# A change to a kernel

A Trainium2 kernel in Tile for eight cores. Each change is traced through the code before it is run; then its result is given, and at the end why.

## The inputs

From the reference program:

~~~python
D_MODEL = 1024
BATCH = 1
SEQ = 512
DEPTH = 1
MIX_WIDTH = 512
FOX_HEAD_DIM = 64
FOX_HEADS = MIX_WIDTH // FOX_HEAD_DIM
FOX_BLOCK = 128
HGRN_KEY_DIM = 64
HGRN_HEADS = MIX_WIDTH // HGRN_KEY_DIM
HGRN_VAL_DIM = MIX_WIDTH // HGRN_HEADS
HGRN_CHUNK = 64
RWKV_HEAD_DIM = 64
RWKV_HEADS = MIX_WIDTH // RWKV_HEAD_DIM
RWKV_DECAY_RANK = 64
RWKV_ICLR_RANK = 64
RWKV_VRES_RANK = 32
RWKV_GATE_RANK = 128
RWKV_LN_EPS = 64e-5
N_BRANCH = 3
D_FF = 2816
CONV_WIDTH = 3
NORM_EPS = 1e-6
MASK_VALUE = -1e30
LOG_FLOOR = 1e-30
FOX_SIZES = (MIX_WIDTH, MIX_WIDTH, MIX_WIDTH, FOX_HEADS)
HGRN_SIZES = (MIX_WIDTH, MIX_WIDTH, MIX_WIDTH, MIX_WIDTH)
RWKV_SIZES = (MIX_WIDTH, MIX_WIDTH, MIX_WIDTH, RWKV_DECAY_RANK, RWKV_ICLR_RANK, RWKV_GATE_RANK)
GATE_SIZES = (D_MODEL, D_MODEL, D_MODEL)
GROUP_SIZES = (sum(FOX_SIZES), sum(HGRN_SIZES), sum(RWKV_SIZES), sum(GATE_SIZES))
N_IN = sum(GROUP_SIZES)
kernel_name = 'hybrid_fox_hgrn2_rwkv7_block'
_first_inputs = setup_float32
~~~

The reference program's inputs, by name, type and shape, before any split over the cores:

~~~text
x: bfloat16 [1, 512, 1024]
c: bfloat16 [1, 1024]
w_ada: bfloat16 [1, 1024, 6144]
b_ada: bfloat16 [1, 6144]
norm1_g: bfloat16 [1, 1024]
norm2_g: bfloat16 [1, 1024]
w_in: bfloat16 [1, 1024, 8456]
fox_b_f: bfloat16 [1, 8]
fox_q_gain: bfloat16 [1, 64]
fox_k_gain: bfloat16 [1, 64]
hgrn_lb: bfloat16 [1, 512]
hgrn_o_gain: bfloat16 [1, 64]
rwkv_mu: bfloat16 [1, 1792]
rwkv_w0: bfloat16 [1, 512]
rwkv_w2: bfloat16 [1, 64, 512]
rwkv_a0: bfloat16 [1, 512]
rwkv_a2: bfloat16 [1, 64, 512]
rwkv_g2: bfloat16 [1, 128, 512]
rwkv_k_k: bfloat16 [1, 512]
rwkv_k_a: bfloat16 [1, 512]
rwkv_r_k: bfloat16 [1, 8, 64]
rwkv_ln_w: bfloat16 [1, 512]
rwkv_ln_b: bfloat16 [1, 512]
rwkv_vres_down: bfloat16 [0, 1024, 32]
rwkv_vres_mu: bfloat16 [0, 32]
rwkv_v0: bfloat16 [0, 512]
rwkv_v2: bfloat16 [0, 32, 512]
w_branch: bfloat16 [1, 3, 512, 1024]
w_out: bfloat16 [1, 1024, 1024]
w_up: bfloat16 [1, 1024, 5632]
conv_w: bfloat16 [1, 3, 5632]
conv_b: bfloat16 [1, 5632]
w_down: bfloat16 [1, 2816, 1024]
~~~

## The kernel

This version passes the check below. Parts that the changes do not touch are left out, as marked.

~~~python
import numpy as np
import ml_dtypes
import concourse.bass as bass
from concourse import mybir
BF = mybir.dt.bfloat16
F32 = mybir.dt.float32
U16 = mybir.dt.uint16
AF = mybir.ActivationFunctionType
OP = mybir.AluOpType
AX = mybir.AxisListType
RG = [list(range(8))]
DECAY = float(np.exp(-0.5))
FOX0, HG0, RW0, GT0 = 0, 1544, 3592, 5384
def input_shard_spec():
    a = ("core_a", "core_b", "hbm")
    spec = {n: (None, a) for n in ("fox_b_f", "rwkv_w0", "rwkv_a0", "rwkv_k_k", "rwkv_k_a", "rwkv_ln_w", "rwkv_ln_b")}
    spec.update({n: (None, None, a) for n in ("rwkv_w2", "rwkv_a2", "rwkv_g2")})
    spec.update({"w_down": (None, a, None), "rwkv_r_k": (None, a, None)})
    return spec
def _tables():
    n = 128
    r = np.arange(n)[:, None]
    c = np.arange(n)[None, :]
    cols, off = [], {}
    def add(name, m):
        off[name] = sum(x.shape[1] for x in cols)
        cols.append(np.asarray(m, np.float32))
# ... lines 28 to 58 left out
def kernel(tc, ins, outs):
    nc = tc.nc
    out = outs[0]
    V, A, G, T, S = nc.vector, nc.scalar, nc.gpsimd, nc.tensor, nc.sync
    with tc.sbuf_pool(name="sb", bufs=1) as sb, tc.sbuf_pool(name="rw", bufs=1) as rwp, \
            tc.psum_pool(name="pp", bufs=1) as pp:
        cnt = [0]
        NB = {"rw1": 24, "rw2": 6, "sm": 24, "ty": 4, "pt": 2, "ss": 8}
        def st(shape, dt=BF, name=None, tag=None):
            cnt[0] += 1
            nm = (name or "t") + "_%d" % cnt[0]
            return sb.tile(shape, dt, name=nm, tag=tag or nm)
        def r1(shape, dt=BF, name="r1", tag=None):
            cnt[0] += 1
            by = int(np.prod(shape[1:])) * (4 if dt == F32 else 2)
            tag = tag or ("sm" if by <= 64 else ("rw1" if by <= 1024 else "rw2"))
            return rwp.tile(shape, dt, tag=tag, name=name + "_%d" % cnt[0], bufs=NB[tag])
        PT = {"pr": 3, "ph": 2, "pf": 2, "pg": 1}
        cyc = ["pr", "ph", "pr", "pf"]
        def ps(tag=None, shape=(128, 512), dt=F32):
            cnt[0] += 1
            if tag is None:
                tag = cyc[cnt[0] % 4]
            return pp.tile(list(shape), dt, tag=tag, name="ps_%d" % cnt[0], bufs=PT[tag])
        def mm(o, l, r, start=True, stop=True, skip=False):
            return T.matmul(o, l, r, start=start, stop=stop, skip_group_check=skip)
        NOSYNC = mybir.DependencyInfo(mybir.DependencyClass.NoSync, mybir.DependencyReason.DATA)
        phase = {"pre": None, "ops": []}
        def act_phase(name):
            pre = A.preload_act_table_set(name)
            for o in phase["ops"]:
                tc.add_manual_dep(pre.ins, o.ins.name, NOSYNC, reason="activation table order")
            phase["pre"], phase["ops"] = pre, []
        def act(o, i, f, **kw):
            ins = A.activation(o, i, f, **kw)
            if f not in (AF.Copy, AF.Identity, AF.Square):
                if phase["pre"] is not None:
                    tc.add_manual_dep(ins.ins, phase["pre"].ins.name, NOSYNC, reason="activation table order")
                phase["ops"].append(ins)
            return ins
        LNEXP, SIG, SILU = "natural_log_exp_and_others", "sigmoid_and_others", "silu_and_others"
        pid = S.partition_id()
# ... lines 101 to 109 left out
        NT = tabs.shape[1]
        tab = st([128, NT], name="tab")
        tdram = nc.inline_tensor(tabs, name="mixtab")
        def tb(name, w=128):
            return tab[:, off[name]: off[name] + w]
        with tc.manual_schedule(engines={mybir.EngineType.SP}):
            ccol = st([128, 8], name="ccol")
# ... lines 117 to 125 left out
            tc.add_manual_dep(ad.ins, xd.ins.name, NOSYNC, reason="x before weights")
            phase["ops"].append(xd)
            act_phase(LNEXP)
            G.dma_start(out=stg[0:8, :], in_=ins["norm1_g"][0].rearrange("(k p) -> k p", p=128))
            G.dma_start(out=stb[2:4, :], in_=ins["rwkv_mu"][0, 1536:1792].rearrange("(k p) -> k p", p=128))
            G.dma_start(out=stb[4:5, 0:64], in_=ins["rwkv_w0"][0:1, :])
            G.dma_start(out=stb[5:6, :].rearrange("p (a b) -> p a b", a=2),
                        in_=ins["rwkv_a0"][0:1, :].unsqueeze(1).broadcast_to([1, 2, 64]))
            G.dma_start(out=stb[6:7, 64:128], in_=ins["rwkv_k_k"][0:1, :])
            G.dma_start(out=stb[7:8, 64:128], in_=ins["rwkv_k_a"][0:1, :])
            win = ins["w_in"][0]
            def wslice(dst, base, w, dyn, split=1):
                for q in range(split):
                    n = 8 // split
                    rows = win[q * n * 128:(q + 1) * n * 128]
                    src = rows[:, bass.ds(pid * dyn + base, w)] if dyn else rows[:, base:base + w]
                    S.dma_start(out=dst[:, q * n:(q + 1) * n], in_=src.rearrange("(k p) n -> p k n", p=128))
            wD = st([128, 8, 256], name="wD")
            wQV = st([128, 8, 128], name="wQV")
            wKA = st([128, 2, 8, 256], name="wKA", tag="bigO")
            wK, wA = wKA[:, 0], wKA[:, 1, :, 0:128]
            wRK = st([128, 8, 128], name="wRK")
            wF = st([128, 8, 1], name="wF")
            wG = st([128, 8, 3, 128], name="wG", tag="bigG")
            wslice(wD, RW0 + 1536, 256, 0, 2)
            S.dma_start(out=stb[0:2, 0:64], in_=ins["rwkv_mu"][0, 0:1024].rearrange("(a b) -> a b", a=2)
                        [:, bass.ds(pid * 64, 64)])
            S.dma_start(out=stb[12:13, 64:128], in_=ins["rwkv_mu"][0:1, bass.ds(pid * 64 + 512, 64)])
            S.dma_start(out=stb[13:14, 64:128], in_=ins["rwkv_mu"][0:1, bass.ds(pid * 64 + 1024, 64)])
            for s in range(2):
                wslice(wRK[:, :, s * 64:(s + 1) * 64], RW0 + 512 * s, 64, 64, 2)
            wa2 = st([128, 128], name="wa2")
            g2 = st([128, 64], name="g2")
            S.dma_start(out=wa2[0:64, 0:64], in_=ins["rwkv_w2"][0])
            S.dma_start(out=wa2[64:128, 0:64], in_=ins["rwkv_a2"][0])
# ... lines 161 to 166 left out
            wslice(wK[:, :, 192:256], 1024, 64, 64, 2)
            S.dma_start(out=tab[:, off["mN"]:off["scan"]], in_=tdram[:, off["mN"]:off["scan"]])
            wslice(wA[:, :, 0:64], 0, 64, 64)
            wslice(wA[:, :, 64:128], 512, 64, 64)
# ... lines 171 to 176 left out
            bfc = st([128, 1], name="bfc")
            S.dma_start(out=bfc[:], in_=ins["fox_b_f"][0:1, :].broadcast_to([128, 1]))
            S.dma_start(out=stx[14:15, 0:64], in_=ins["rwkv_r_k"][0, 0:1, :])
            S.dma_start(out=tab[:, 128:off["mN"]], in_=tdram[:, 128:off["mN"]])
            rowb = st([128, 3, 64], name="rowb")
            S.dma_start(out=rowb[:, 0], in_=ins["hgrn_o_gain"][0:1, :].broadcast_to([128, 64]))
            S.dma_start(out=g2[:], in_=ins["rwkv_g2"][0])
            S.dma_start(out=rowb[:, 1], in_=ins["rwkv_ln_w"][0:1, :].broadcast_to([128, 64]))
            S.dma_start(out=rowb[:, 2], in_=ins["rwkv_ln_b"][0:1, :].broadcast_to([128, 64]))
            for b in range(3):
                wslice(wG[:, :, b], GT0 + 1024 * b, 128, 128)
            ada2 = st([128, 8, 512], name="ada2", tag="bigW")
            a2d = S.dma_start(out=ada2[:], in_=ins["w_ada"][0, :, bass.ds(pid * 512 + 2048, 512)]
                        .rearrange("(k p) n -> p k n", p=128))
        ident = tb("ident")
        cst = st([128, 8], F32, name="cst")
        V.memset(cst[:, 0:1], 1e-6)
        V.memset(cst[:, 1:2], 10.0 * float(np.log(2.0)))
        V.memset(cst[:, 2:3], 64e-5)
        def warm(rhs, n, tag="pf"):
            p = ps(tag)
            w = rhs.free_size() if hasattr(rhs, "free_size") else 512
            for _ in range(n):
                mm(p[:, 0:512], ones[:, 0:128], rhs)
# ... lines 201 to 211 left out
        V.tensor_copy(col[:], pst[:, 0:10])
        def mod_part(w, n, bias, tag="pf"):
            p = ps(tag)
            for q in range(n):
                for k in range(8):
                    mm(p[:, q:q + 1], w[:, k, q * 128:(q + 1) * 128], cond[:, k:k + 1], k == 0, k == 7)
            m = st([128, n], F32, name="mine")
            V.tensor_tensor(m[:], p[:, 0:n], bias, OP.add)
            return m
        def gather(dst, src, pat):
            with tc.collective(replica_groups=RG, shared_outs=[dst], sems=1) as cc:
                (recv,) = cc.sems
                inc = cc.remote_dma_broadcast_einops(dst, src, remote_sem=recv, **pat)
                cc.wait_inc(recv, inc, acquire=[dst])
# ... lines 226 to 235 left out
        ph = [ps("ph" if q == 3 else "pr", (128, 2, 512), BF) for q in range(4)]
# ... lines 237 to 253 left out
        for b in (1, 0, 2):
            src = ins["w_branch"][0, b].rearrange("(r f p) n -> f r p n", r=8, f=4, p=16)
            for f in range(4):
                d = S.dma_start(out=wb[:, b, f, :], in_=src[f])
                tc.add_manual_dep(d.ins, a2d.ins.name, NOSYNC, reason="load order")
# ... lines 259 to 272 left out
        for hh in range(2):
            for j in range(3):
# ... lines 275 to 277 left out
                S.dma_start(out=stc[hh * 12 + j * 4 + 3: hh * 12 + j * 4 + 4, 0:m],
                            in_=ins["conv_b"][0:1, bass.ds(pid * 352 + hh * 2816 + j * 128, m)])
        psb = ps("pf", (128, 1024), BF)
        T.transpose(psb[:, 0:32], stb[:], ident[0:32, 0:32])
        warm(xn[:, 3, 0:512], 6)
        cb = st([128, 32], F32, name="cb")
        cbi = V.tensor_copy(cb[:], psb[:, 0:32])
        tc.add_manual_dep(cbi.ins, hl_.ins.name, NOSYNC, reason="after the normalised input")
        V.tensor_copy(cb[64:128, 0:1], cb[64:128, 12:13])
        omc = st([128, 32], F32, name="omc")
        V.tensor_scalar(omc[:], cb[:], -1.0, 1.0, op0=OP.mult, op1=OP.add)
        chain = [None]
        def linked(first, last):
            if chain[0] is not None:
                tc.add_manual_dep(first.ins, chain[0].ins.name, NOSYNC, reason="projection order")
            chain[0] = last
        def proj(w, m, tag):
            p = ps(tag)
            ms = [mm(p[0:m, :], w(k), hT[:, k, :], k == 0, k == 7) for k in range(8)]
            linked(ms[0], ms[7])
            return p
        def shift_mix(p, m, ci, own=False):
            m = m if isinstance(m, slice) else slice(0, m)
            o = st([128, 512], name="mix") if own else r1([128, 512], name="mix")
            act(o[m], p[m, :], AF.Copy, scale=omc[m, ci:ci + 1])
            V.scalar_tensor_tensor(o[m, 1:512], p[m, 0:511], cb[m, ci:ci + 1], o[m, 1:512], OP.mult, OP.add)
            return o
        def bcn(ap, n):
            return ap.unsqueeze(1).broadcast_to([128, n, 128])
        mT2 = shift_mix(proj(lambda k: wD[:, k, 0:128], 128, "pr"), 128, 2)
        mT1 = shift_mix(proj(lambda k: wRK[:, k], 128, "pr"), 128, 0)
        ZN = st([128, 7, 4, 128], name="ZN")
        for l in range(7):
            G.tensor_copy(ZN[:, l], bcn(ident, 4))
        act_phase(SIG)
        lo = r1([128, 512], name="lo")
        act(lo[0:64], mT2[0:64], AF.Tanh)
        V.tensor_copy(lo[64:128], mT2[64:128])
        pz = ps("pr")
        mm(pz[0:64, :], wa2[0:64, 0:64], lo[0:64])
        pa = ps("pr")
        mm(pa[:], wa2[64:128, :], lo[64:128])
        sg = st([64, 8, 65], F32, name="sg", tag="sgx")
        V.memset(sg[:], 0.0)
        act(sg[:, :, 1:65], pz[0:64, :].rearrange("p (c t) -> p c t", c=8), AF.Sigmoid, bias=cb[0:64, 4:5])
        av = r1([128, 512], name="av")
        act(av[:], pa[:], AF.Sigmoid, bias=cb[:, 5:6])
        act_phase(LNEXP)
        def sigm(o, i, shape=(128, 512)):
            e = sb.tile(list(shape), F32, name="sge_%d" % cnt[0], tag="sge")
            cnt[0] += 1
            act(e[:], i, AF.Exp, scale=-1.0)
            G.tensor_scalar(e[:], e[:], 1e30, None, op0=OP.min)
            act(e[:], e[:], AF.Ln, bias=1.0)
            act(o, e[:], AF.Exp, scale=-1.0)
        kk0 = r1([64, 512], F32, name="kk0")
        V.tensor_scalar(kk0[:], mT1[64:128], cb[64:128, 6:7], None, op0=OP.mult)
        ksq = r1([64, 512], name="ksq")
        act(ksq[:], kk0[:], AF.Square)
        pn = ps("pr")
        mm(pn[0:64, :], ones[0:64, 0:64], ksq[:])
        tab_scan = tb("scan", 520)
        cc = st([64, 8, 65], F32, name="cc", tag="ccx")
        V.tensor_tensor_scan(cc[:].rearrange("p a b -> p (a b)"), tab_scan[0:64],
                             sg[:].rearrange("p a b -> p (a b)"), 0.0, OP.mult, OP.add)
        kn = r1([64, 512], F32, name="kn")
        V.tensor_scalar(kn[:], pn[0:64, :], 1e-24, None, op0=OP.max)
        act(kn[:], kn[:], AF.Ln, scale=float(2 ** 20))
        act(kn[:], kn[:], AF.Exp, scale=-0.5, bias=LN10[0:64])
        P = st([64, 8, 65], name="P")
        act(P[:], cc[:], AF.Exp, scale=-DECAY)
        Pi = r1([64, 8, 64], name="Pi")
        act(Pi[:], cc[:, :, 1:65], AF.Exp, scale=DECAY)
        PC32 = st([64, 8, 1], F32, name="PC32")
        act(PC32[:], cc[:, :, 64:65], AF.Exp, scale=-DECAY)
        tk = r1([128, 512], name="tk")
        V.tensor_scalar(tk[64:128], av[64:128], cb[64:128, 7:8], omc[64:128, 7:8], op0=OP.mult, op1=OP.add)
        kp = r1([64, 512], name="kp")
        V.tensor_tensor(kp[:], mT1[64:128], tk[64:128], OP.mult)
        kk = r1([64, 512], name="kk")
        V.tensor_tensor(kk[:], kk0[:], kn[:], OP.mult)
        kb = r1([64, 512], name="kb")
        V.tensor_tensor(kb[:], kk[:], av[0:64], OP.mult)
        v3 = lambda t: t[:].rearrange("p (c t) -> p c t", c=8)
        al, be, ka, rh, rk, beh, kah = [r1([64, 512], name=n) for n in ("al", "be", "ka", "rh", "rk", "beh", "kah")]
        V.tensor_tensor(v3(al), v3(kk), P[:, :, 0:64], OP.mult)
        V.tensor_tensor(v3(be), v3(kb), Pi[:], OP.mult)
        V.tensor_tensor(v3(ka), v3(kp), Pi[:], OP.mult)
        V.tensor_tensor(v3(rh), mT1[0:64].rearrange("p (c t) -> p c t", c=8), P[:, :, 1:65], OP.mult)
        G.tensor_tensor(v3(beh), v3(be), PC32[:].broadcast_to([64, 8, 64]), OP.mult)
        G.tensor_tensor(v3(kah), v3(ka), PC32[:].broadcast_to([64, 8, 64]), OP.mult)
        G.tensor_tensor(rk[:], mT1[0:64], kp[:], OP.mult)
        def tilemm(l, r):
            p = ps("pr", (128, 4, 128))
            for i in range(4):
                mm(p[:, i], l(i), r(i))
            return p
        sl = lambda t: (lambda i: t[:, i * 128:(i + 1) * 128])
        MT = r1([128, 4, 128], name="MT")
        act(MT[:], tilemm(sl(be), sl(al))[:], AF.Copy, scale=-1.0)
        Mn = r1([128, 4, 128], name="Mn")
        act(Mn[:], tilemm(sl(al), sl(be))[:], AF.Copy, scale=-1.0)
        Y0, T0 = ZN[:, 5], ZN[:, 6]
        V.copy_predicated(Y0, bcn(tb("mY1"), 4).bitcast(U16), MT[:])
        V.copy_predicated(T0, bcn(tb("mT1"), 4).bitcast(U16), Mn[:])
        pT4 = proj(lambda k: wQV[:, k], 128, "ph")
        mV = shift_mix(pT4, slice(64, 128), 13)
        qog = st([128, 512], F32, name="qog")
        for hf in range(2):
            V.tensor_copy(qog[hf * 64:hf * 64 + 64, 0:256], pT4[0:64, hf * 256:hf * 256 + 256])
        hV = st([128, 4, 64], name="hV")
        fV = st([128, 4, 64], name="fV")
        ftok = st([128, 4, 64], F32, name="ftok")
        ogv = qog[:, 256:512].rearrange("p (a b) -> p a b", a=4)
        for t2 in range(2):
            p = ps("ph" if t2 else "pf", (128, 2, 256))
            for j in range(2):
                i = t2 * 2 + j
# ... lines 396 to 398 left out
            V.tensor_copy(ogv[:, q], p[:, :, 128:192])
            V.tensor_copy(ftok[:, q], p[:, :, 0:64])
            V.tensor_copy(hV[:, q], p[:, :, 64:128])
            V.tensor_copy(fV[:, q], p[:, :, 192:256])
        psx = ps("pf", (128, 1024), BF)
        T.transpose(psx[:, 0:32], stx[:], ident[0:32, 0:32])
        cx = st([128, 32], F32, name="cx")
        V.tensor_copy(cx[:], psx[:, 0:32])
        qkg = st([128, 1], F32, name="qkg")
        V.tensor_scalar(qkg[0:64], cx[0:64, 12:13], 0.125, None, op0=OP.mult)
        V.tensor_copy(qkg[64:128], cx[64:128, 12:13])
        rkc = st([64, 1], name="rkc")
        V.tensor_copy(rkc[:], cx[0:64, 14:15])
        pT0 = proj(lambda k: wA[:, k], 128, "pf")
        qk32 = st([128, 512], F32, name="qk32")
        V.tensor_copy(qk32[:], pT0[:])
        pff = ps("pf")
        ms = [mm(pff[:, i:i + 1], hT[:, k, i * 128:(i + 1) * 128], wF[:, k], k == 0, k == 7)
              for i in range(4) for k in range(8)]
        linked(ms[0], ms[-1])
        zf = st([128, 4], F32, name="zf")
        V.tensor_scalar(zf[:], pff[:, 0:4], bfc[:], None, op0=OP.add)
        mT3 = shift_mix(proj(lambda k: wD[:, k, 128:256], 128, "pg"), 128, 3, True)
        glo = st([128, 512], name="glo")
        sigm(glo[:], mT3[:])
        b64 = lambda ap: ap.broadcast_to([128, 4, 64])
        NTm = r1([128, 4, 128], name="NTm")
        V.tensor_tensor(NTm[:], tilemm(sl(ka), sl(al))[:], bcn(tb("mN"), 4), OP.mult)
        def totok(src, name, rhs, b0=0):
            p = ps("pr", (128, 8, 64))
            for i in range(4):
                mm(p[:, i], src[b0:b0 + 64, i * 128:(i + 1) * 128], rhs)
            return p
        id64 = ident[0:64, 0:64]
        rV = r1([128, 4, 64], name="rV")
        A.copy(rV[:], totok(mV, "v", ident[64:128, 64:128], 64)[:, 0:4])
        rVc = r1([128, 4, 64], name="rVc")
        A.copy(rVc[:], totok(mV, "vc", tb("cen", 64)[64:128], 64)[:, 0:4])
        Rr = r1([128, 4, 128], name="Rr")
        act(Rr[:, :, 0:64], totok(al, "al", id64)[:, 0:4], AF.Copy, scale=-1.0)
        pNV = ps("pr", (128, 8, 64))
        for i in range(4):
            mm(pNV[:, i], NTm[:, i], rVc[:, i])
        act(Rr[:, :, 64:128], pNV[:, 0:4], AF.Copy, scale=-1.0)
        pbg = ps("pg", (128, 512))
        for i in range(4):
            mm(pbg[:, 256 + i:257 + i], rk[:, i * 128:(i + 1) * 128], rkc[:])
            mm(pbg[:, i * 64:(i + 1) * 64], glo[:, i * 128:(i + 1) * 128], g2[:])
        grw = st([128, 4, 64], F32, name="grw")
        A.copy(grw[:], pbg[:, 0:256].rearrange("p (a b) -> p a b", a=4))
        bon = r1([128, 4, 1], F32, name="bon")
        V.tensor_copy(bon[:], pbg[:, 256:260].unsqueeze(2))
        bv = st([128, 4, 64], F32, name="bv")
        G.tensor_tensor(bv[:], rV[:], b64(bon[:]), OP.mult)
        G.tensor_tensor(bv[:], bv[:], rowb[:, 2:3].broadcast_to([128, 4, 64]), OP.add)
        G.tensor_tensor(bv[:], bv[:], grw[:], OP.mult)
        gl = st([128, 4, 64], F32, name="gl")
        G.tensor_tensor(gl[:], grw[:], rowb[:, 1:2].broadcast_to([128, 4, 64]), OP.mult)
        gs = st([128, 3, 512], name="gs", tag="gsx")
        def gate_steps():
            for b in range(3):
                p = ps("pg")
                for k in range(8):
                    m_ = mm(p[:], wG[:, k, b], hT[:, k, :], k == 0, k == 7)
                    if k == 7:
                        sigm(gs[:, b], p[:])
                    yield m_
        gates = gate_steps()
        def fill(after, n):
            for m_ in [x for _, x in zip(range(n), gates)]:
                tc.add_manual_dep(m_.ins, after.ins.name, NOSYNC, reason="between the inversion's products")
        TY = []
        for hf in range(2):
            TY.append(([T0[:, hf * 2 + i] for i in range(2)], [Y0[:, hf * 2 + i] for i in range(2)]))
        for li, h in enumerate([2, 4, 8, 16, 32]):
            for hf in range(2):
                Tm, Y = TY[hf]
                p = ps("pr", (128, 4, 128))
                for i in range(2):
                    la = mm(p[:, i], MT[:, hf * 2 + i], Tm[i])
                fill(la, 1)
                Z = ZN[:, li, hf * 2:hf * 2 + 2]
                V.copy_predicated(Z, bcn(tb("rm%d" % h), 2).bitcast(U16), p[:, 0:2])
                p2 = ps("pr", (128, 4, 128))
                for i in range(2):
                    la = mm(p2[:, i], Z[:, i], Y[i])
                if h < 32:
                    for i in range(2):
                        la = mm(p2[:, 2 + i], Y[i], Z[:, i])
                fill(la, 2)
                ty = r1([128, 4, 128], name="ty", tag="ty")
                n = 4 if h < 32 else 2
                A.copy(ty[:, 0:n], p2[:, 0:n])
                TY[hf] = ([ty[:, 2], ty[:, 3]], [ty[:, 0], ty[:, 1]])
        RbT = r1([128, 4, 128], name="RbT")
        V.tensor_tensor(RbT[:], tilemm(sl(be), sl(rh))[:], bcn(tb("mR"), 4), OP.mult)
        RkT = r1([128, 4, 128], name="RkT")
        V.tensor_tensor(RkT[:], tilemm(sl(ka), sl(rh))[:], bcn(tb("mR"), 4), OP.mult)
        bt = r1([128, 4, 64], name="bt")
        A.copy(bt[:], totok(beh, "bt", id64)[:, 0:4])
        kt = r1([128, 4, 64], name="kt")
        A.copy(kt[:], totok(kah, "kt", id64)[:, 0:4])
        dgP = r1([64, 8, 64], name="dgP")
        G.tensor_tensor(dgP[:], ident[0:64, 0:64].unsqueeze(1).broadcast_to([64, 8, 64]),
                        PC32[:].broadcast_to([64, 8, 64]), OP.mult)
        pW = tilemm(lambda i: TY[i // 2][1][i % 2], lambda i: Rr[:, i])
        Wn = r1([128, 4, 128], name="Wn")
        A.copy(Wn[:], pW[:])
        pGT = [ps("pr", (64, 8, 64)) for _ in range(2)]
        GT = r1([64, 4, 2, 64], name="GT")
        Hs = r1([64, 4, 2, 64], F32, name="Hs")
        dgv = dgP[:].rearrange("p (i h) k -> p i h k", h=2)
        for hf in range(2):
            pr = slice(hf * 64, hf * 64 + 64)
            for i in range(4):
                mm(pGT[hf][:, i], Wn[pr, i, 0:64], bt[pr, i])
            for i in range(4):
                mm(pGT[hf][:, 4 + i], kt[pr, i], rVc[pr, i], True, False)
                mm(pGT[hf][:, 4 + i], bt[pr, i], Wn[pr, i, 64:128], False, True)
        V.tensor_tensor(GT[:, :, 0], pGT[0][:, 0:4], dgv[:, :, 0], OP.add)
        A.copy(Hs[:, :, 1], pGT[1][:, 4:8])
        V.tensor_tensor(GT[:, :, 1], pGT[1][:, 0:4], dgv[:, :, 1], OP.add)
        A.copy(Hs[:, :, 0], pGT[0][:, 4:8])
        pQ = ps("pr", (64, 4, 128))
        for i in range(4):
            mm(pQ[:, i], id64, rh[:, i * 128:(i + 1) * 128], True, False)
            mm(pQ[:, i], Wn[:, i, 0:64], RbT[:, i], False, True)
        QT = r1([64, 4, 128], name="QT")
        A.copy(QT[:], pQ[:])
        Sst = [None]
        s1 = r1([64, 64], name="S1", tag="ss")
        V.tensor_copy(s1[:], Hs[:, 0, 0])
        Sst.append(s1)
        for c in range(1, 7):
            p = ps("pr", (64, 512))
            mm(p[:, 0:64], GT[:, c // 2, c % 2], Sst[c][:])
            sn = r1([64, 64], name="Sn", tag="ss")
            V.tensor_tensor(sn[:], p[:, 0:64], Hs[:, c // 2, c % 2], OP.add)
            Sst.append(sn)
        pO = ps("pr", (128, 8, 64))
        for i in range(4):
            mm(pO[:, i], RkT[:, i], rVc[:, i], True, False)
            mm(pO[:, i], RbT[:, i], Wn[:, i, 64:128], False, True)
            for hf in range(2):
                c = 2 * i + hf
                if c == 0:
                    continue
                mm(pO[hf * 64:hf * 64 + 64, i], QT[:, i, hf * 64:hf * 64 + 64], Sst[c][:], False, hf == 1, skip=True)
        ytok = [st([128, 4, 64], name="ytok") for _ in range(3)]
        osq = r1([128, 4, 64], F32, name="osq")
        act(osq[:], pO[:, 0:4], AF.Square)
        oc = r1([128, 4, 64], F32, name="oc")
        V.tensor_tensor(oc[:], pO[:, 0:4], gl[:], OP.mult)
        var = r1([128, 4], F32, name="var")
        V.tensor_reduce(var[:], osq[:], AX.X, OP.add)
        act(var[:], var[:], AF.Ln, bias=EPSG, scale=1.0 / 64)
        act(var[:], var[:], AF.Exp, scale=-0.5)
        V.tensor_tensor(oc[:], oc[:], b64(var[:].unsqueeze(2)), OP.mult)
        V.tensor_tensor(ytok[2][:], oc[:], bv[:], OP.add)
        ab = st([128, 4, 64], F32, name="ab")
        V.scalar_tensor_tensor(ab[:], ftok[:], -1.0, ftok[:], OP.mult, OP.max)
        act(ab[:], ab[:], AF.Exp, scale=-1.0)
        act(ab[:], ab[:], AF.Ln, bias=1.0)
        lg32 = st([128, 4, 64], F32, name="lg32")
        V.scalar_tensor_tensor(lg32[:], ftok[:], 0.0, ab[:], OP.min, OP.subtract)
        lk = st([128, 4, 64], F32, name="lk")
        G.tensor_tensor(lk[:], lg32[:], ftok[:], OP.subtract)
        ktok = st([128, 4, 64], name="ktok")
        act(ktok[:], lk[:], AF.Exp)
        sgq = st([128, 512], name="sgq")
        sigm(sgq[:], qog[:])
        hq = st([128, 2, 128], name="hq")
        hk = st([128, 2, 128], name="hk")
        G.tensor_tensor(hq[:].rearrange("p a b -> p (a b)"), qog[:, 0:256], sgq[:, 0:256], OP.mult)
        gg = st([128, 4, 64], F32, name="gg")
        phk = ps("ph", (128, 4, 256), BF)
        for i in range(4):
            T.transpose(phk[(i // 2) * 64:(i // 2) * 64 + 64, 0, (i % 2) * 128:(i % 2) * 128 + 128], ktok[:, i], ident)
        V.tensor_copy(hk[:].rearrange("p a b -> p (a b)"), phk[:, 0])
        lg = st([128, 2, 2, 64], name="lg")
        for j in range(2):
            V.tensor_scalar(lg[:, j], lg32[:].rearrange("p (h j) k -> p j h k", j=2)[:, j], float(np.log(1e-30)),
                            None, op0=OP.max)
        EK = st([128, 2, 2, 8, 128], name="EK", tag="bigX")
        E, kE = EK[:, 0], EK[:, 1]
        for j in range(2):
            lgl = lg[:, j].rearrange("p h k -> p (h k)")
            for q in range(2):
                p = ps("ph", (128, 4, 128))
                mm(p[:].rearrange("p a b -> p (a b)"), lgl,
                   tab[:, off["c64"] + q * 512: off["c64"] + q * 512 + 512])
                act(E[:, j, q * 4:q * 4 + 4], p[:], AF.Exp)
        qE = st([128, 2, 8, 128], name="qE", tag="bigM")
        for j in range(2):
            V.tensor_tensor(qE[:, j], E[:, j], hq[:, j:j + 1].broadcast_to([128, 8, 128]), OP.mult)
            G.tensor_tensor(kE[:, j, 0:7], E[:, j, 0:7], hk[:, j:j + 1].broadcast_to([128, 7, 128]), OP.mult)
        pSf = ps("ph", (128, 8, 64))
        mm(pSf[:, 0:4].rearrange("p a b -> p (a b)"), tb("csuf"), lg[:].rearrange("p j h b -> p (j h b)"))
        ptot = ps("ph", (128, 512))
        for i in range(4):
            for hf in range(2):
                mm(ptot[hf * 64:hf * 64 + 64, i:i + 1], lg[:, i % 2, i // 2], ones[:, 0:1])
        etot = st([128, 4], F32, name="etot")
        act(etot[:], ptot[:, 0:4], AF.Exp)
        ksf = st([128, 4, 64], name="ksf")
        act(ksf[:].rearrange("p (h j) k -> p j h k", j=2),
            pSf[:, 0:4].rearrange("p (j h) k -> p j h k", j=2), AF.Exp)
        V.tensor_tensor(ksf[:], ksf[:], ktok[:], OP.mult)
        G.tensor_tensor(gg[:], ogv, sgq[:, 256:512].rearrange("p (a b) -> p a b", a=4), OP.mult)
        G.tensor_tensor(gg[:], gg[:], rowb[:, 0:1].broadcast_to([128, 4, 64]), OP.mult)
        AT = st([128, 4, 128], name="AT")
        lv = [64, 32, 16, 8, 4, 2, 1]
        sec = lambda ap, h: ap.rearrange("p t (b s h) -> p t b s h", s=2, h=h)[:, :, :, 1]
        for hf in range(2):
            pr = slice(hf * 64, hf * 64 + 64)
            dst = AT[:, hf * 2:hf * 2 + 2]
            p = ps("ph", (128, 2, 256))
            for j in range(2):
                mm(p[:, 0, j * 128:(j + 1) * 128], hk[pr, j], hq[pr, j])
            V.tensor_tensor(dst, p[:, 0].rearrange("p (t c) -> p t c", t=2), bcn(tb("hm0"), 2), OP.mult)
        for hf in range(2):
            pr = slice(hf * 64, hf * 64 + 64)
            dst = AT[:, hf * 2:hf * 2 + 2]
            for l0, ls in ((0, lv[0:4]), (4, lv[4:7])):
                p = ps("ph", (128, 4, 2, 64))
                for q, h in enumerate(ls):
                    for j in range(2):
                        rhs = qE[pr, j, l0 + q].rearrange("p (b s h) -> p b s h", s=2, h=h)[:, :, 1]
                        mm(p[:, q, j].rearrange("p (b h) -> p b h", h=h), kE[pr, j, l0 + q], rhs)
                for q, h in enumerate(ls):
                    V.copy_predicated(sec(dst, h), sec(bcn(tb("hm%d" % h), 2), h).bitcast(U16),
                                      p[:, q].rearrange("p t (b h) -> p t b h", h=h))
        pHh = ps("ph", (128, 8, 64))
        for i in range(3):
            for hf in range(2):
# ... lines 634 to 645 left out
            pHo = ps("ph", (128, 8, 64))
# ... lines 647 to 687 left out
        V.tensor_copy(ka_[64:65], pcu[64:65, :])
        V.tensor_tensor(ka_[96:97], pcu[64:65, :], ka_[64:65], OP.subtract)
        nmx = st([128, 4], F32, name="nmx")
        rsm = st([128, 4], F32, name="rsm")
        Pm = st([128, 4, 512], name="Pm")
        for i in range(4):
            n = (i + 1) * 128
            p = ps("pf")
            mm(p[:, 0:n], qa[0:97, i * 128:(i + 1) * 128], ka_[0:97, 0:n], True, False)
            mm(p[:, i * 128:n], ident, tb("caus"), False, True)
            V.tensor_reduce(nmx[:, i:i + 1], p[:, 0:n], AX.X, OP.max, negate=True)
            act(Pm[:, i, 0:n], p[:, 0:n], AF.Exp, bias=nmx[:, i:i + 1], accum_out=rsm[:, i:i + 1])
        V.reciprocal(rsm[:], rsm[:])
        pfo = ps("pf", (128, 8, 64))
        for i in range(4):
            pt = ps("pf", (128, 8, 128), BF)
            for s in range(i + 1):
                T.transpose(pt[:, s], Pm[:, i, s * 128:(s + 1) * 128], ident)
            PTt = r1([128, 4, 128], name="PT", tag="pt")
            A.copy(PTt[:, 0:i + 1], pt[:, 0:i + 1])
            for s in range(i + 1):
                mm(pfo[:, i], PTt[:, s], fV[:, s], s == 0, s == i)
        V.tensor_tensor(ytok[0][:], pfo[:, 0:4], b64(rsm[:].unsqueeze(2)), OP.mult)
        gr = st([128, 8, 3, 64], name="gr")
        mine2 = mod_part(ada2, 4, cx[:, 8:12], "pg")
        mod2 = st([128, 32], F32, name="mod2")
        with tc.collective(replica_groups=RG, shared_outs=[gr[:], mod2[:]], sems=2) as cc_:
# ... lines 715 to 722 left out
        V.scalar_tensor_tensor(G2[:], sc2, 1.0, cx[:, 0:8], OP.add, OP.mult)
        pxo = ps("pf", (128, 16, 64), BF)
        for k in range(8):
            T.transpose(pxo[:, k], xo[:, k * 128:(k + 1) * 128], id64)
        xoT = st([128, 8, 64], name="xoT")
        V.tensor_copy(xoT[:], pxo[:, 0:8])
        pcv = ps("pf", (128, 1024), BF)
        T.transpose(pcv[:, 0:32], stc[:], ident[0:32, 0:32])
        cv = st([128, 32], F32, name="cv")
        V.tensor_copy(cv[:], pcv[:, 0:32])
        g2b = st([128, 1024], name="g2b", tag="ccx")
        dg = st([128, 8, 128], name="dg", tag="bigM")
        for k in range(8):
            G.tensor_scalar(dg[:, k], ident, gt2[:, k:k + 1], None, op0=OP.mult)
        for q in range(2):
            p = ps("ph")
            for k in range(4):
                mm(p[:, k * 128:(k + 1) * 128], ones[:, 0:128], dg[:, q * 4 + k])
            A.copy(g2b[:, q * 512:(q + 1) * 512], p[:])
        for j in range(3):
            m = 128 if j < 2 else 96
            G.tensor_tensor(wdn[0:m, j], wdn[0:m, j], g2b[0:m], OP.mult)
        yT = st([64, 3, 512], name="yT")
        yr = st([128, 3, 4, 64], name="yr")
        mg = [None] * 3
        with tc.collective(replica_groups=RG, shared_outs=[yr[:]], sems=3) as cc_:
            def send(b):
                p = ps(None, (128, 1024), BF)
                for i in range(4):
                    T.transpose(p[0:64, i * 128:(i + 1) * 128], ytok[b][:, i], ident)
                V.tensor_copy(yT[:, b], p[0:64, 0:512])
                return cc_.remote_dma_broadcast_einops(yr[:, b], yT[:, b], remote_sem=cc_.sems[b],
                                                       rearrange="R (f p) (S t) -> S (R p) f t",
                                                       sizes={"f": 4, "S": 8})
            inc = send(1)
            send(0)
            cc_.wait_inc(cc_.sems[1], inc, acquire=[yr[:, 1]])
            cc_.wait_inc(cc_.sems[0], inc, acquire=[yr[:, 0]])
            send(2)
            cc_.wait_inc(cc_.sems[2], inc, acquire=[yr[:, 2]])
        for b in (1, 0, 2):
            p = ps(None, (128, 8, 64))
            for kt_ in range(8):
                for f in range(4):
# ... lines 767 to 776 left out
        mgb = mg[2]
        px = ps(None, (128, 8, 64))
        for kt_ in range(8):
            for k in range(8):
                mm(px[:, kt_], wo[:, k, kt_ * 128:(kt_ + 1) * 128], mgb[:, k], k == 0, k == 7)
        k64 = lambda ap: ap.unsqueeze(2).broadcast_to([128, 8, 64])
        x1 = st([128, 8, 64], F32, name="x1", tag="sgx")
        V.tensor_tensor(x1[:], px[:], k64(gt1), OP.mult)
# ... lines 785 to 792 left out
        r2 = r1([128, 64], F32, name="r2")
        act(r2[:], pq[:, 0:64], AF.Ln, bias=EPS6, scale=1.0 / 1024)
        act(r2[:], r2[:], AF.Exp, scale=-0.5)
        h2a = r1([128, 8, 64], F32, name="h2a")
        V.tensor_tensor(h2a[:], x1g[:], r2[:].unsqueeze(1).broadcast_to([128, 8, 64]), OP.mult)
        h2 = r1([128, 8, 64], name="h2")
        for k in range(8):
            if k in (1, 4, 7):
                phase["ops"].append(act(h2[:, k], h2a[:, k], AF.Identity, bias=sh2[:, k:k + 1]))
            else:
                V.tensor_scalar(h2[:, k], h2a[:, k], sh2[:, k:k + 1], None, op0=OP.add)
# ... lines 804 to 878 left out
~~~

## The check

Each version is built for the chip and then run in the instruction-level simulator with its race detector on. The run must end, and the outputs must be finite and agree with the reference within bounds. A version can fail by a data race, a semaphore race, a deadlock, NaN or inf, wrong values, a read of memory that it has not written, or a refusal by the build. The simulator fills memory that was never written with NaN and refuses most reads of bytes that still belong to an earlier tile. Tile gives a tile its slot at its first write; tiles of one tag take their slots in the order in which the code first writes them, while other ready work may be reordered; a deadlock over slots is found when the kernel is built.

## Change 1, to the kernel above

~~~diff
--- before.py
+++ after.py
@@ -140,7 +140,7 @@
                     rows = win[q * n * 128:(q + 1) * n * 128]
                     src = rows[:, bass.ds(pid * dyn + base, w)] if dyn else rows[:, base:base + w]
                     S.dma_start(out=dst[:, q * n:(q + 1) * n], in_=src.rearrange("(k p) n -> p k n", p=128))
-            wD = st([128, 8, 256], name="wD")
+            wD = st([128, 8, 256], name="wD", tag="bigD")
             wQV = st([128, 8, 128], name="wQV")
             wKA = st([128, 2, 8, 256], name="wKA", tag="bigO")
             wK, wA = wKA[:, 0], wKA[:, 1, :, 0:128]
@@ -324,7 +324,7 @@
         act(av[:], pa[:], AF.Sigmoid, bias=cb[:, 5:6])
         act_phase(LNEXP)
         def sigm(o, i, shape=(128, 512)):
-            e = sb.tile(list(shape), F32, name="sge_%d" % cnt[0], tag="sge")
+            e = sb.tile(list(shape), F32, name="sge_%d" % cnt[0], tag="sge", bufs=2)
             cnt[0] += 1
             act(e[:], i, AF.Exp, scale=-1.0)
             G.tensor_scalar(e[:], e[:], 1e30, None, op0=OP.min)
@@ -367,8 +367,8 @@
         G.tensor_tensor(v3(beh), v3(be), PC32[:].broadcast_to([64, 8, 64]), OP.mult)
         G.tensor_tensor(v3(kah), v3(ka), PC32[:].broadcast_to([64, 8, 64]), OP.mult)
         G.tensor_tensor(rk[:], mT1[0:64], kp[:], OP.mult)
-        def tilemm(l, r):
-            p = ps("pr", (128, 4, 128))
+        def tilemm(l, r, tag="pr"):
+            p = ps(tag, (128, 4, 128))
             for i in range(4):
                 mm(p[:, i], l(i), r(i))
             return p
@@ -418,42 +418,34 @@
         linked(ms[0], ms[-1])
         zf = st([128, 4], F32, name="zf")
         V.tensor_scalar(zf[:], pff[:, 0:4], bfc[:], None, op0=OP.add)
+        ab = st([128, 4, 64], F32, name="ab")
+        V.scalar_tensor_tensor(ab[:], ftok[:], -1.0, ftok[:], OP.mult, OP.max)
+        act(ab[:], ab[:], AF.Exp, scale=-1.0)
+        act(ab[:], ab[:], AF.Ln, bias=1.0)
+        lg32 = st([128, 4, 64], F32, name="lg32")
+        V.scalar_tensor_tensor(lg32[:], ftok[:], 0.0, ab[:], OP.min, OP.subtract)
+        lk = st([128, 4, 64], F32, name="lk")
+        G.tensor_tensor(lk[:], lg32[:], ftok[:], OP.subtract)
+        ktok = st([128, 4, 64], name="ktok")
+        act(ktok[:], lk[:], AF.Exp)
+        sgq = st([128, 512], name="sgq")
+        sigm(sgq[:], qog[:])
+        hq = st([128, 2, 128], name="hq")
+        hk = st([128, 2, 128], name="hk")
+        G.tensor_tensor(hq[:].rearrange("p a b -> p (a b)"), qog[:, 0:256], sgq[:, 0:256], OP.mult)
+        gg = st([128, 4, 64], F32, name="gg")
+        phk = ps("ph", (128, 4, 256), BF)
+        for i in range(4):
+            T.transpose(phk[(i // 2) * 64:(i // 2) * 64 + 64, 0, (i % 2) * 128:(i % 2) * 128 + 128], ktok[:, i], ident)
+        V.tensor_copy(hk[:].rearrange("p a b -> p (a b)"), phk[:, 0])
+        lg = st([128, 2, 2, 64], name="lg")
+        for j in range(2):
+            V.tensor_scalar(lg[:, j], lg32[:].rearrange("p (h j) k -> p j h k", j=2)[:, j], float(np.log(1e-30)),
+                            None, op0=OP.max)
         mT3 = shift_mix(proj(lambda k: wD[:, k, 128:256], 128, "pg"), 128, 3, True)
         glo = st([128, 512], name="glo")
         sigm(glo[:], mT3[:])
         b64 = lambda ap: ap.broadcast_to([128, 4, 64])
-        NTm = r1([128, 4, 128], name="NTm")
-        V.tensor_tensor(NTm[:], tilemm(sl(ka), sl(al))[:], bcn(tb("mN"), 4), OP.mult)
-        def totok(src, name, rhs, b0=0):
-            p = ps("pr", (128, 8, 64))
-            for i in range(4):
-                mm(p[:, i], src[b0:b0 + 64, i * 128:(i + 1) * 128], rhs)
-            return p
-        id64 = ident[0:64, 0:64]
-        rV = r1([128, 4, 64], name="rV")
-        A.copy(rV[:], totok(mV, "v", ident[64:128, 64:128], 64)[:, 0:4])
-        rVc = r1([128, 4, 64], name="rVc")
-        A.copy(rVc[:], totok(mV, "vc", tb("cen", 64)[64:128], 64)[:, 0:4])
-        Rr = r1([128, 4, 128], name="Rr")
-        act(Rr[:, :, 0:64], totok(al, "al", id64)[:, 0:4], AF.Copy, scale=-1.0)
-        pNV = ps("pr", (128, 8, 64))
-        for i in range(4):
-            mm(pNV[:, i], NTm[:, i], rVc[:, i])
-        act(Rr[:, :, 64:128], pNV[:, 0:4], AF.Copy, scale=-1.0)
-        pbg = ps("pg", (128, 512))
-        for i in range(4):
-            mm(pbg[:, 256 + i:257 + i], rk[:, i * 128:(i + 1) * 128], rkc[:])
-            mm(pbg[:, i * 64:(i + 1) * 64], glo[:, i * 128:(i + 1) * 128], g2[:])
-        grw = st([128, 4, 64], F32, name="grw")
-        A.copy(grw[:], pbg[:, 0:256].rearrange("p (a b) -> p a b", a=4))
-        bon = r1([128, 4, 1], F32, name="bon")
-        V.tensor_copy(bon[:], pbg[:, 256:260].unsqueeze(2))
-        bv = st([128, 4, 64], F32, name="bv")
-        G.tensor_tensor(bv[:], rV[:], b64(bon[:]), OP.mult)
-        G.tensor_tensor(bv[:], bv[:], rowb[:, 2:3].broadcast_to([128, 4, 64]), OP.add)
-        G.tensor_tensor(bv[:], bv[:], grw[:], OP.mult)
-        gl = st([128, 4, 64], F32, name="gl")
-        G.tensor_tensor(gl[:], grw[:], rowb[:, 1:2].broadcast_to([128, 4, 64]), OP.mult)
         gs = st([128, 3, 512], name="gs", tag="gsx")
         def gate_steps():
             for b in range(3):
@@ -490,10 +482,42 @@
                 n = 4 if h < 32 else 2
                 A.copy(ty[:, 0:n], p2[:, 0:n])
                 TY[hf] = ([ty[:, 2], ty[:, 3]], [ty[:, 0], ty[:, 1]])
+        NTm = r1([128, 4, 128], name="NTm")
+        V.tensor_tensor(NTm[:], tilemm(sl(ka), sl(al), "ph")[:], bcn(tb("mN"), 4), OP.mult)
+        def totok(src, name, rhs, b0=0):
+            p = ps("ph", (128, 8, 64))
+            for i in range(4):
+                mm(p[:, i], src[b0:b0 + 64, i * 128:(i + 1) * 128], rhs)
+            return p
+        id64 = ident[0:64, 0:64]
+        rV = r1([128, 4, 64], name="rV")
+        A.copy(rV[:], totok(mV, "v", ident[64:128, 64:128], 64)[:, 0:4])
+        rVc = r1([128, 4, 64], name="rVc")
+        A.copy(rVc[:], totok(mV, "vc", tb("cen", 64)[64:128], 64)[:, 0:4])
+        Rr = r1([128, 4, 128], name="Rr")
+        act(Rr[:, :, 0:64], totok(al, "al", id64)[:, 0:4], AF.Copy, scale=-1.0)
+        pNV = ps("ph", (128, 8, 64))
+        for i in range(4):
+            mm(pNV[:, i], NTm[:, i], rVc[:, i])
+        act(Rr[:, :, 64:128], pNV[:, 0:4], AF.Copy, scale=-1.0)
+        pbg = ps("pg", (128, 512))
+        for i in range(4):
+            mm(pbg[:, 256 + i:257 + i], rk[:, i * 128:(i + 1) * 128], rkc[:])
+            mm(pbg[:, i * 64:(i + 1) * 64], glo[:, i * 128:(i + 1) * 128], g2[:])
+        grw = st([128, 4, 64], F32, name="grw")
+        A.copy(grw[:], pbg[:, 0:256].rearrange("p (a b) -> p a b", a=4))
+        bon = r1([128, 4, 1], F32, name="bon")
+        V.tensor_copy(bon[:], pbg[:, 256:260].unsqueeze(2))
+        bv = st([128, 4, 64], F32, name="bv")
+        G.tensor_tensor(bv[:], rV[:], b64(bon[:]), OP.mult)
+        G.tensor_tensor(bv[:], bv[:], rowb[:, 2:3].broadcast_to([128, 4, 64]), OP.add)
+        G.tensor_tensor(bv[:], bv[:], grw[:], OP.mult)
+        gl = st([128, 4, 64], F32, name="gl")
+        G.tensor_tensor(gl[:], grw[:], rowb[:, 1:2].broadcast_to([128, 4, 64]), OP.mult)
         RbT = r1([128, 4, 128], name="RbT")
-        V.tensor_tensor(RbT[:], tilemm(sl(be), sl(rh))[:], bcn(tb("mR"), 4), OP.mult)
+        V.tensor_tensor(RbT[:], tilemm(sl(be), sl(rh), "ph")[:], bcn(tb("mR"), 4), OP.mult)
         RkT = r1([128, 4, 128], name="RkT")
-        V.tensor_tensor(RkT[:], tilemm(sl(ka), sl(rh))[:], bcn(tb("mR"), 4), OP.mult)
+        V.tensor_tensor(RkT[:], tilemm(sl(ka), sl(rh), "ph")[:], bcn(tb("mR"), 4), OP.mult)
         bt = r1([128, 4, 64], name="bt")
         A.copy(bt[:], totok(beh, "bt", id64)[:, 0:4])
         kt = r1([128, 4, 64], name="kt")
@@ -555,30 +579,6 @@
         act(var[:], var[:], AF.Exp, scale=-0.5)
         V.tensor_tensor(oc[:], oc[:], b64(var[:].unsqueeze(2)), OP.mult)
         V.tensor_tensor(ytok[2][:], oc[:], bv[:], OP.add)
-        ab = st([128, 4, 64], F32, name="ab")
-        V.scalar_tensor_tensor(ab[:], ftok[:], -1.0, ftok[:], OP.mult, OP.max)
-        act(ab[:], ab[:], AF.Exp, scale=-1.0)
-        act(ab[:], ab[:], AF.Ln, bias=1.0)
-        lg32 = st([128, 4, 64], F32, name="lg32")
-        V.scalar_tensor_tensor(lg32[:], ftok[:], 0.0, ab[:], OP.min, OP.subtract)
-        lk = st([128, 4, 64], F32, name="lk")
-        G.tensor_tensor(lk[:], lg32[:], ftok[:], OP.subtract)
-        ktok = st([128, 4, 64], name="ktok")
-        act(ktok[:], lk[:], AF.Exp)
-        sgq = st([128, 512], name="sgq")
-        sigm(sgq[:], qog[:])
-        hq = st([128, 2, 128], name="hq")
-        hk = st([128, 2, 128], name="hk")
-        G.tensor_tensor(hq[:].rearrange("p a b -> p (a b)"), qog[:, 0:256], sgq[:, 0:256], OP.mult)
-        gg = st([128, 4, 64], F32, name="gg")
-        phk = ps("ph", (128, 4, 256), BF)
-        for i in range(4):
-            T.transpose(phk[(i // 2) * 64:(i // 2) * 64 + 64, 0, (i % 2) * 128:(i % 2) * 128 + 128], ktok[:, i], ident)
-        V.tensor_copy(hk[:].rearrange("p a b -> p (a b)"), phk[:, 0])
-        lg = st([128, 2, 2, 64], name="lg")
-        for j in range(2):
-            V.tensor_scalar(lg[:, j], lg32[:].rearrange("p (h j) k -> p j h k", j=2)[:, j], float(np.log(1e-30)),
-                            None, op0=OP.max)
         EK = st([128, 2, 2, 8, 128], name="EK", tag="bigX")
         E, kE = EK[:, 0], EK[:, 1]
         for j in range(2):
@@ -742,7 +742,7 @@
         for j in range(3):
             m = 128 if j < 2 else 96
             G.tensor_tensor(wdn[0:m, j], wdn[0:m, j], g2b[0:m], OP.mult)
-        yT = st([64, 3, 512], name="yT")
+        yT = st([64, 3, 512], name="yT", tag="bigD")
         yr = st([128, 3, 4, 64], name="yr")
         mg = [None] * 3
         with tc.collective(replica_groups=RG, shared_outs=[yr[:]], sems=3) as cc_:
~~~

### Trace

1. Hunks in diff order.
 - `wD` gets tag "bigD" in pool `sb`, bufs=1: 8*256*2 = 4096 B per partition.
 - `sigm` requests its tile with bufs=2 on tag "sge": 512*4 = 2048 B per slot.
 - `tilemm` takes a PSUM tag, default "pr".
 - The block `ab` to `lg` moves up to just after `zf`. It touches PSUM "ph" (`phk`), "sge" (`sgq`) and its own `st` tiles.
 - The block `NTm` to `gl` moves below the inversion loop. Its `tilemm` and `totok` now use "ph"; `pbg` stays on "pg".
 - `RbT`, `RkT`, `bt`, `kt` take "ph".
 - The old copy of the `ab` block is deleted.
 - `yT` [64,3,512] takes tag "bigD": 3072 B.

2. Does `yT` land on `wD` while `wD` is still needed? The readers of `wD` are `wD[:, k, 0:128]` in `mT2` and `wD[:, k, 128:256]` in `mT3`. Both projections are coded before the inversion loop. The first write of `yT` is `V.tensor_copy(yT[:, b], p[0:64, 0:512])` in `send`, far below. The release of `wD` depends on its DMA writes and those 16 matmuls, and none of them needs `yT`. The slot is the larger size, 4096 B, so 3072 B fits. `yT` is only the local source of the broadcast; the remote destination `yr` keeps its own tag. Each `yT[:, b]` is wholly written over 64 partitions before its send, so no `wD` bytes are sent.

3. Space: "sge" grows by 2048 B, and sharing "bigD" removes 3072 B. The net is 1024 B less, and PSUM keeps its 3+2+2+1 = 8 banks.

4. "sge" order. Before it was `glo`, three gates, `sgq`; now it is `sgq`, `glo`, gate 0, gate 1, gate 2. With two slots, gate 0 takes the slot of `sgq`. The last access there is `act(o, e[:], AF.Exp, scale=-1.0)`, which depends on `qog`, from `pT4`, and on no gate. Gate 1 takes the slot of `glo`, fed by `mT3`, and gate 2 takes gate 0's. Every wait points to earlier code.

5. Names in the moved `ab` block. `ftok` and `qog` are filled in the `t2` loop and the `hf` copies above; lines 396 to 398 of that loop are left out, but both filled tiles precede the new position. `qog[:, 256:512]` is written through `ogv`, columns 0:256 by `V.tensor_copy(qog[...], pT4...)`. `lk` reads `lg32` and `ftok`; `ktok` reads `lk`. `phk[:, 0]` is 256 columns: i=0 and 1 fill partitions 0:64, columns 0:128 and 128:256; i=2 and 3 fill 64:128. All 128x256 elements exist before `hk` copies them. `gg` is only allocated here; its first write still follows `ksf`. The operands keep their memories: GpSimd gets `lg32`, `ftok`, `qog`, `sgq`, all SBUF.

6. Activation tables. The activations in the moved `ab` block are Exp and Ln, and `act_phase(LNEXP)` before `sigm` is still the latest printed phase at the new place. The edges run from that preload to each op, and a later preload waits for `phase["ops"]`. Moving ops earlier inside the phase creates no backward edge.

7. Names in the moved `NTm` block. Does the inversion loop use anything that is now defined later? The loop reads `MT`, `ZN`, `T0`, `Y0`, `tb("rm..")` and the gates; the gates read `wG`, `hT` and write `gs`. None of these is `NTm`, `rV`, `rVc`, `Rr`, `id64` or `totok`. After the block `id64` is used by `bt`, `kt`, `pQ` and the `xo` transposes, all below its definition. `b64` stays above. `bv` needs `rV`, `bon`, `rowb`, `grw`, all made before it in the block. `pW` reads `Rr` after the block; the `oc` line reads `gl` much later.

8. "pg" has one bank. The order is now `mT3`, gate 0, gate 1, gate 2, `pbg`, then `mod_part(..., "pg")`. Could `pbg` wait for a gate that is never completed? Gate matmuls number 3*8 = 24. Fills draw 1+2 = 3 per half, so 5*2*3 = 30. At li=0, hf=0 matmuls 1 to 3 are taken; at li=1, hf=0 numbers 7 to 9, with number 8 emitting `sigm(gs[:, 0], p[:])` before gate 1 allocates; at li=3, hf=1 numbers 22 to 24, the last with its `sigm`. The six draws of li=4 find an empty generator. So all gates close before `pbg`. Gate 0 waits for the two reads of `mT3`'s bank in `shift_mix`; the `fill` edge waits for `la`, earlier code. The chain through `linked` puts `mT3` after `pff`, also earlier.

9. "ph" has two banks. The order near here: `pT4`, the t2=1 tile, `phk`, `NTm`'s product, `rV`, `rVc`, `al`, `pNV`, `RbT`, `RkT`, `bt`, `kt`, then the EK tiles. `phk` takes the bank of `pT4`, whose readers are `mV`'s mix and the `qog` copies, before it. `NTm`'s tile takes the t2=1 bank, read by four copies. `rV` takes that of `phk`, read by the `hk` copy. From there each tile is read by the line that requests it, before the next first write. Two banks suffice, with no cycle.

10. "pr" now sees the loop tiles followed by `pW`, two `pGT`, `pQ`. `pQ` takes the bank of `pW`, read by `A.copy(Wn[:], pW[:])` before `pGT`. The next tile takes `pGT[0]`, whose readers end at `Hs[:, :, 0]`, above.

11. "rw1", 24 slots. The loop takes only "ty" from this pool, and `mT3` is an `st` tile, so the order stays: `mT2` 1, `mT1` 2, `lo` 3, `av` 4, ..., `rk` 15, `MT` 18, `mV` 20, `NTm` 21, `rV` 22, `rVc` 23, `Rr` 24, `RbT` 25. The late readers of `rk`, `al`, `ka` in the moved block lie before `RbT`; `mT2` ended at `lo`. Left-out tiles before `mT2` would shift all numbers alike, and from `rk` to its last reader only nine further tiles appear. "ty": the last level's tiles stay live to `pW`, and nothing requests "ty" between. `pW` reads `ty[:, 0]` and `ty[:, 1]`, which the n=2 copy writes.

12. `ps(None)` chooses by `cnt[0] % 4`. The same `st`, `r1`, `ps` and `sigm` calls occur, merely reordered, so the count at `send` and below is unchanged.

13. PSUM groups. In `pbg` each matmul is a whole group; the Trainium skill says `first_mm` clears bits and not data, so a later start leaves columns 256 to 259 intact. Each `tilemm` product likewise stands alone, so the change of bank does not alter values. Same-bank accesses from PE and readers are ordered by Tile through tile dependencies.

14. Weighing. Arithmetic is unchanged; only order and slots move. The riskiest new access is `pbg` on the single "pg" bank behind the gates, closed by 24 gate matmuls against 30 draws; next is `yT` over `wD`, closed by `mT3` being the last reader. The left-out parts remain a small uncertainty. The forecast is that this version should pass.

Verdict before the run: it passes the check (chance of passing: 91 in 100).

### Result

The version passed the check.

## Why change 1 passed

A near version was refused by the build:

~~~text
ValueError: Not enough space for pool "rw" with 43.75 kb per partition, max_allocated=0 in MemoryType.SB. There was 43.34375 kb per partition left
Pool allocated at kernel.py:74
~~~

From that version to this one:

~~~diff
--- before.py
+++ after.py
@@ -141,5 +141,5 @@
                     src = rows[:, bass.ds(pid * dyn + base, w)] if dyn else rows[:, base:base + w]
                     S.dma_start(out=dst[:, q * n:(q + 1) * n], in_=src.rearrange("(k p) n -> p k n", p=128))
-            wD = st([128, 8, 256], name="wD")
+            wD = st([128, 8, 256], name="wD", tag="bigD")
             wQV = st([128, 8, 128], name="wQV")
             wKA = st([128, 2, 8, 256], name="wKA", tag="bigO")
@@ -743,5 +743,5 @@
             m = 128 if j < 2 else 96
             G.tensor_tensor(wdn[0:m, j], wdn[0:m, j], g2b[0:m], OP.mult)
-        yT = st([64, 3, 512], name="yT")
+        yT = st([64, 3, 512], name="yT", tag="bigD")
         yr = st([128, 3, 4, 64], name="yr")
         mg = [None] * 3
~~~

The place where it could most easily have broken is SBUF space. `bufs=2` on "sge" adds a second slot of 512 float32, 2048 B per partition.

The near version differs only in lacking `tag="bigD"` on `wD` and `yT`. It kept `yT`'s own 3*512*2 = 3072 B, and the build refused pool "rw": 43.75 KiB wanted, 43.34375 KiB left, 416 B short. By the same sums, not run, the earlier kernel with one "sge" slot left 45.34375 KiB. The shared slot, at the larger size of 4096 B, returns the 3072 B, so this version should have 46.34375 KiB left.

The sharing is sound because `wD`'s last reader is `mT3 = shift_mix(proj(lambda k: wD[:, k, 128:256]...`, which needs nothing from `yT`. `yT` is first written much later, in `V.tensor_copy(yT[:, b], p[0:64, 0:512])`, and each part is wholly written before its broadcast.

The deciding rule comes from the message: the pools must fit the partition space left. That two tiles of one tag share a slot of the larger size comes from the code's use of tags with `bufs=1` and Tile's slot rule.

On a chip. No chip run of this version is shown, and a pass in the simulator leaves that open.

The trace in hindsight. The forecast was right. Steps 2 and 3 decided it: "The net is 1024 B less" recounts as +2048 - 3072, and the near version shows that without the 3072 B the build fails by 416 B. No step that the verdict rests on is found false, but three details are. Step 11 numbers the "rw1" tiles by their `r1` calls, while a slot is given at the first write: `beh` and `kah` are first written before `rk`, so `rk` is the 17th and seven further tiles, not nine, come before its last reader is done. Either count is far below 24. Step 9's "read by the line that requests it" does not hold for `pNV`, which a later `act` line reads, still before the next "ph" tile is written. Step 7 counts `rowb` among the tiles made in the block, but it is loaded far above. The other recounts agree: 24 gate matmuls against 30 draws, and `RbT` as the 25th "rw1" tile. The pass settles the slot orders on "sge", "pg" and "ph", which the build found free of deadlock. Step 5 leaned slightly on left-out lines 396 to 398, and the left-out parts held no surprise.

To carry over. When a change adds a slot to a tag and pays for it by sharing another tag, add up both in bytes and check that the old tile's last reader needs nothing made from the new tile.
